# A change to a kernel

A Trainium2 kernel in raw Bass. Each change is traced through the code before it is run; then its result is given, and at the end why.

## The inputs

From the reference program:

~~~python
D_MODEL = 1024
BATCH = 1
SEQ = 256
DEPTH = 4
N_MIXERS = 3
SB_HEADS = 16
SB_HEAD_DIM = D_MODEL // SB_HEADS
SB_BLOCK = 128
SSD_EXPAND = 2
SSD_D_INNER = SSD_EXPAND * D_MODEL
SSD_HEAD_DIM = 64
SSD_HEADS = SSD_D_INNER // SSD_HEAD_DIM
SSD_GROUPS = 8
SSD_HPG = SSD_HEADS // SSD_GROUPS
SSD_STATE = 128
SSD_CONV = 4
SSD_CHUNK = 128
SSD_CONV_DIM = SSD_D_INNER + 2 * SSD_GROUPS * SSD_STATE
SSD_IN_DIM = SSD_D_INNER + SSD_CONV_DIM + SSD_HEADS
SSD_NORM_GROUP = SSD_D_INNER // SSD_GROUPS
SC_WIDTH = 3
D_FF = 2816
RMS_EPS = 1e-6
N_SB_LAYERS = (DEPTH + 2) // 3
N_SSD_LAYERS = (DEPTH + 1) // 3
N_SC_LAYERS = DEPTH // 3
kernel_name = "hybrid_sb_ssd_shortconv_macaron"
_drawn_inputs = setup_inputs
def setup_inputs(seed: int = 0) -> dict:
    key = jax.random.key(seed)
    ks = jax.random.split(key, 24)
    f32 = jnp.float32
    def wn(k, shape, fan_in):
        return jax.random.normal(k, shape, f32) * (fan_in ** -0.5)
    def gain(k, shape):
        return 1.0 + 0.01 * jax.random.normal(k, shape, f32)
    dt0 = jnp.exp(jax.random.uniform(ks[14], (N_SSD_LAYERS, SSD_HEADS), f32)
                  * (np.log(0.1) - np.log(0.001)) + np.log(0.001))
    dt_bias = dt0 + jnp.log(-jnp.expm1(-dt0))
    return {
        "x": jax.random.normal(ks[0], (BATCH, SEQ, D_MODEL), f32),
        "ffn1_norm": gain(ks[1], (DEPTH, D_MODEL)),
        "ffn1_w_gu": wn(ks[2], (DEPTH, D_MODEL, 2 * D_FF), D_MODEL),
        "ffn1_w_down": wn(ks[3], (DEPTH, D_FF, D_MODEL), D_FF),
        "mix_norm": gain(ks[4], (DEPTH, D_MODEL)),
        "ffn2_norm": gain(ks[5], (DEPTH, D_MODEL)),
        "ffn2_w_gu": wn(ks[6], (DEPTH, D_MODEL, 2 * D_FF), D_MODEL),
        "ffn2_w_down": wn(ks[7], (DEPTH, D_FF, D_MODEL), D_FF),
        "sb_w_qkv": wn(ks[8], (N_SB_LAYERS, D_MODEL, 3 * D_MODEL), D_MODEL),
        "sb_w_o": wn(ks[9], (N_SB_LAYERS, D_MODEL, D_MODEL), D_MODEL),
        "ssd_w_in": wn(ks[10], (N_SSD_LAYERS, D_MODEL, SSD_IN_DIM), D_MODEL),
        "ssd_conv_w": wn(ks[11], (N_SSD_LAYERS, SSD_CONV, SSD_CONV_DIM), SSD_CONV),
        "ssd_conv_b": 0.01 * jax.random.normal(ks[12], (N_SSD_LAYERS, SSD_CONV_DIM), f32),
        "ssd_dt_bias": dt_bias,
        "ssd_a_log": jnp.log(jax.random.uniform(ks[15], (N_SSD_LAYERS, SSD_HEADS), f32, 1.0, 16.0)),
        "ssd_d": gain(ks[16], (N_SSD_LAYERS, SSD_HEADS)),
        "ssd_norm": gain(ks[17], (N_SSD_LAYERS, SSD_D_INNER)),
        "ssd_w_out": wn(ks[18], (N_SSD_LAYERS, SSD_D_INNER, D_MODEL), SSD_D_INNER),
        "sc_w_in": wn(ks[19], (N_SC_LAYERS, D_MODEL, 3 * D_MODEL), D_MODEL),
        "sc_conv_w": wn(ks[20], (N_SC_LAYERS, SC_WIDTH, D_MODEL), SC_WIDTH),
        "sc_w_out": wn(ks[21], (N_SC_LAYERS, D_MODEL, D_MODEL), D_MODEL),
        "final_norm": gain(ks[22], (D_MODEL,)),
    }
def setup_inputs(seed=0):
    import zlib
    import numpy as np
    out = dict(_drawn_inputs(seed))
    spreads = {}
    factors = {'ffn1_norm': 5.483,
     'mix_norm': 2.973,
     'ffn2_norm': 7.427,
     'ssd_conv_b': 26.811,
     'ssd_d': 64.0,
     'ssd_norm': 56.256,
     'final_norm': 31.819}
    for name, (base, spread) in spreads.items():
        noise = np.random.default_rng([zlib.crc32(name.encode()), seed]).standard_normal(out[name].shape)
        drawn = base * np.exp(spread * noise) if base else spread * noise
        out[name] = __import__('jax').numpy.asarray(drawn.astype(out[name].dtype))
    for name, factor in factors.items():
        out[name] = (out[name] * factor).astype(out[name].dtype)
    return out
~~~

## The kernel

This version passes the check below. Parts that the changes do not touch are left out, as marked.

~~~python
from contextlib import ExitStack
import concourse.bass as bass
from concourse import mybir
F32 = mybir.dt.float32
F32R = mybir.dt.float32r
ACT = mybir.ActivationFunctionType
ALU = mybir.AluOpType
P = 128
SEQ, D, DFF = 256, 1024, 2816
HALVES = SEQ // P
KD = D // P
NB = D // 512
QUARTERS = NB * HALVES
EPS = 1e-6
HEADS, HEAD_DIM = 16, 64
HEADS_PER_J = 4
SSD_IN, SSD_INNER, SSD_G, SSD_HPG, SSD_P, SSD_N = 6176, 2048, 8, 4, 64, 128
SSD_HEADS = SSD_G * SSD_HPG
SSD_CONV, SSD_CONV_DIM = 4, 4096
SC_W = 3
ARENA = 16000
LOG_EXP_SET = 6
BLOCK = 2048
# ... lines 24 to 30 stand in the diff
    return 1 if UNITS[u] == "H" else 2
def ffn_order():
    order = []
    for u, kind in enumerate(UNITS):
        down = [(u - 1, f"D{j}") for j in range(down_parts(u - 1))] if u else []
        if kind == "P":
            order += [(u, "G0"), (u, "G1")] + down[:1] + [(u, "U0"), (u, "U1")] + down[1:]
        elif kind == "H":
            order += [(u, "H0"), (u, "H1")] + down
        else:
            order += [(u, "B11"), (u, "T1"), (u, "B22")] + down + [(u, "T3"), (u, "B21"), (u, "T2"), (u, "T4")]
    return order + [(len(UNITS) - 1, f"D{j}") for j in range(down_parts(len(UNITS) - 1))]
N_UNITS, N_SUMS = len(UNITS), UNITS.count("S")
FFN_ORDER = ffn_order()
HOME = {"T1": "B11", "T2": "B11", "T3": "B12", "T4": "B21"}
LAST_USE = {"B11": "T2", "B12": "T3", "B22": "T3", "B21": "T4"}
SUM_STEP = {"T1": 1, "T3": 2, "T2": 3, "T4": 4}
FILLERS = (((0,), (1,)), ((), (2,)), ((), (3,)), ((), (4,)))
LAST_FILLERS = ((5,), (6,), (7,))
PHASES = [("ffn", 0, 0), ("attention", 0, 0), ("ffn", 0, 1),
          ("ffn", 1, 0), ("ssd", 1, 0), ("ffn", 1, 1),
          ("ffn", 2, 0), ("conv", 2, 0), ("ffn", 2, 1),
          ("ffn", 3, 0), ("attention", 3, 1), ("ffn", 3, 1)]
BLOCKS = {"ffn": len(FFN_ORDER), "attention": 4 + 8 + 4, "ssd": 1 + 8 + 16 + 8, "conv": 16 + 4}
def build_trunk(nc, x, ffn1_norm, ffn1_w_gu, ffn1_w_down, mix_norm, ffn2_norm, ffn2_w_gu,
                ffn2_w_down, sb_w_qkv, sb_w_o, ssd_w_in, ssd_conv_w, ssd_conv_b, ssd_dt_bias,
                ssd_a_log, ssd_d, ssd_norm, ssd_w_out, sc_w_in, sc_conv_w, sc_w_out, final_norm,
                out):
    base, total = [], 0
    for kind, _, _ in PHASES:
        base.append(total)
        total += BLOCKS[kind]
    base.append(total)
    n_phases = len(PHASES)
    def nth(kind, p):
        return sum(1 for k, _, _ in PHASES[:p] if k == kind)
    def before(p, **per_phase):
        return sum(per_phase.get(k, 0) for k, _, _ in PHASES[:p])
    def rows_before(p):
        return before(p, attention=1, conv=1)
    def raw_base(p):
        return before(p, ssd=3 * SSD_G, conv=2 * KD)
    def chan_base(p):
        return before(p, ssd=4 * SSD_G, conv=KD)
    def tap_base(p):
        return before(p, ssd=3 * 4 * SSD_G, conv=SC_W * KD)
    def tap_count(p, g, c, i):
        return tap_base(p) + 12 * g + 6 * (c // 2) + 2 * (i - 1) + c % 2 + 1
    def src_base(p):
        return before(p, conv=KD)
    def mt_base(p):
        return before(p, attention=4, ssd=SSD_G, conv=KD)
    def mtp_base(p):
        return before(p, attention=4, ssd=SSD_G)
    def ssd_chunk(g, c):
        return (2 * g, 2 * g + 1, SSD_INNER // P + g, SSD_INNER // P + SSD_G + g)[c]
    def sets_beside(i):
        bounds = (0, 0, 2, 5, 9, 12, 16)
        return list(range(bounds[i], bounds[i + 1]))
    def out_blocks(kind):
        return {"attention": (12, 2), "ssd": (25, 4), "conv": (16, 2)}[kind]
    def rows(w, r0, nr, c0, nc_):
        return w[r0:r0 + nr * P, c0:c0 + nc_].rearrange("(k p) c -> p k c", p=P)
    def mixer_block(kind, index, i):
        if kind == "attention":
            wqkv, wo = sb_w_qkv[index], sb_w_o[index]
            if i < 4:
                n, kh = divmod(i, 2)
                return [(0, 512, 4, 512, rows(wqkv, 512 * kh, 4, 2 * D + 512 * n, 512))]
            if i < 12:
                j, kh = divmod(i - 4, 2)
                return [(0, 256, 4, 512, rows(wqkv, 512 * kh, 4, 256 * j, 256)),
                        (256, 256, 4, 512, rows(wqkv, 512 * kh, 4, D + 256 * j, 256))]
            kh, n = divmod(i - 12, NB)
            return [(0, 512, 4, 512, rows(wo, 512 * kh, 4, 512 * n, 512))]
        if kind == "ssd":
            win, wout = ssd_w_in[index], ssd_w_out[index]
            if i == 0:
                return [(0, SSD_HEADS, KD, SSD_HEADS, rows(win, 0, KD, SSD_IN - SSD_HEADS, SSD_HEADS))]
            if i < 9:
                n, kh = divmod(i - 1, 2)
                return [(0, 512, 4, 512, rows(win, 512 * kh, 4, 512 * n, 512))]
            if i < 25:
                g, kh = divmod(i - 9, 2)
                b0 = 2 * SSD_INNER
                return [(0, 256, 4, 512, rows(win, 512 * kh, 4, SSD_INNER + 256 * g, 256)),
                        (256, 128, 4, 512, rows(win, 512 * kh, 4, b0 + P * g, P)),
                        (384, 128, 4, 512, rows(win, 512 * kh, 4, b0 + SSD_G * SSD_N + P * g, P))]
            kq, n = divmod(i - 25, NB)
            return [(0, 512, 4, 512, rows(wout, 512 * kq, 4, 512 * n, 512))]
        win, wout = sc_w_in[index], sc_w_out[index]
        if i < 16:
            j, kh = divmod(i, 2)
            return [(P * s, P, 4, 3 * P, rows(win, 512 * kh, 4, D * c + P * j, P))
                    for s, c in enumerate((1, 2, 0))]
        kh, n = divmod(i - 16, NB)
        return [(0, 512, 4, 512, rows(wout, 512 * kh, 4, 512 * n, 512))]
    def block_columns(n):
        p = max(q for q in range(n_phases) if base[q] <= n)
        kind, i = PHASES[p][0], n - base[p]
        if kind == "ssd" and i == 0:
            return KD * SSD_HEADS
        return 4 * 3 * P if kind == "conv" and i < 16 else BLOCK
    def dmas_of(p, i):
        kind, _, index = PHASES[p]
        if kind != "ffn":
            return len(mixer_block(kind, index, i))
        return 2 if FFN_ORDER[i][1][0] in "HD" else 1
    home, loaded, slot_of, loads = {}, {}, {}, []
    last_in, so_far = [None] * STAGE_SLOTS, [0] * STAGE_SLOTS
    def place(p, i, name, n_dmas):
        n = base[p] + i
        slots = range(SSD_STAGE_SLOTS if PHASES[p][0] == "ssd" else STAGE_SLOTS)
        slot = min(slots, key=lambda q: -1 if last_in[q] is None else last_in[q])
        freed = None if last_in[slot] is None else loads[last_in[slot]][3]
        last_op = n
        if name in LAST_USE:
            last_op = base[p] + FFN_ORDER.index((FFN_ORDER[i][0], LAST_USE[name]))
        last_in[slot] = len(loads)
        so_far[slot] += 16 * n_dmas
        loads.append((p, i, name, last_op, slot, freed))
        return slot, so_far[slot]
    for p, (kind, _, index) in enumerate(PHASES):
        for i in range(BLOCKS[kind]):
            n = base[p] + i
            if kind != "ffn":
                slot_of[n], loaded[n] = place(p, i, None, dmas_of(p, i))
                continue
            u, name = FFN_ORDER[i]
            if name == "T1":
                home[p, u, "B12"] = place(p, i, "B12", 1)
            if name in HOME:
                slot_of[n], loaded[n] = home[p, u, HOME[name]]
            else:
                slot_of[n], loaded[n] = home[p, u, name] = place(p, i, name, dmas_of(p, i))
    def sums_before(f, u):
        return N_SUMS * f + UNITS[:u].count("S")
    def hidden_banks_before(f, u):
        return f * sum(down_parts(v) for v in range(N_UNITS)) + sum(down_parts(v) for v in range(u))
    ctx = ExitStack()
    with ctx:
        ctx.enter_context(nc.allow_non_contiguous_dma(reason="parameter rows"))
        def sb(name, shape, dt=F32):
            return ctx.enter_context(nc.sbuf_tensor(name, shape, dt))
        def sem(name):
            return ctx.enter_context(nc.semaphore(name))
        stage = [sb(f"stage{i}", [P, BLOCK]) for i in range(SSD_STAGE_SLOTS)]
        w_hi = [sb(f"w_hi{i}", [P, BLOCK], F32R) for i in range(SPLIT_SLOTS)]
        w_lo = [sb(f"w_lo{i}", [P, BLOCK], F32R) for i in range(SPLIT_SLOTS)]
        x_res = sb("x_res", [P, HALVES, D])
        xt_hi = sb("xt_hi", [P, KD, SEQ], F32R)
        xt_lo = sb("xt_lo", [P, KD, SEQ], F32R)
        mt_hi = sb("mt_hi", [P, 2 * KD, SEQ], F32R)
        mt_lo = sb("mt_lo", [P, 2 * KD, SEQ], F32R)
        N_NORM, N_TAP = 3 * 4 * KD, SSD_CONV * SSD_CONV_DIM // P
        N_REST = SSD_INNER // P + SSD_CONV_DIM // P + SC_W * KD
        par = sb("par", [P, N_NORM + N_TAP + N_REST])
        ident = sb("ident", [P, P])
        ones = sb("ones", [P, P])
        upper = sb("upper", [P, P])
        neg_lower = sb("neg_lower", [P, P])
        neg_ones = sb("neg_ones", [P, P])
        keep = sb("keep", [P, P])
        bar = sb("bar", [P, P])
        ss = sb("ss", [P, QUARTERS])
        ms = sb("ms", [P, 4])
        rstd = sb("rstd", [P, 2])
        half_rstd = sb("half_rstd", [P, 2])
        rstd_diag = sb("rstd_diag", [P, HALVES, P])
        rstd_row = sb("rstd_row", [P, SEQ])
        neg_half = sb("neg_half", [P, 2])
        arena = sb("arena", [P, ARENA])
        FFN_SLOTS = STAGE_SLOTS - SSD_STAGE_SLOTS
        TOP = ARENA - FFN_SLOTS * BLOCK
        stage += [arena[:, TOP + BLOCK * i:TOP + BLOCK * (i + 1)] for i in range(FFN_SLOTS)]
        used = [0]
        def area(n, fresh=False):
            if fresh:
                used[0] = 0
            v = arena[:, used[0]:used[0] + n]
            used[0] += n
            assert used[0] <= ARENA, used[0]
            return v
        xg = area(QUARTERS * 512, True).rearrange("p (i c) -> p i c", i=QUARTERS)
        xn = area(HALVES * D).rearrange("p (h c) -> p h c", h=HALVES)
# ... lines 216 to 222 stand in the diff
        q_t = area(2 * 2 * SEQ).rearrange("p (b c t) -> p b c t", b=2, c=2)
        k_t = area(2 * 2 * SEQ).rearrange("p (b c t) -> p b c t", b=2, c=2)
        z_abs = area(2 * 384).rearrange("p (b c) -> p b c", b=2)
        z_exp = area(2 * 384).rearrange("p (b c) -> p b c", b=2)
        z_ln = area(2 * 384).rearrange("p (b c) -> p b c", b=2)
        softplus = area(2 * 384).rearrange("p (b c) -> p b c", b=2)
        log_att = area(2 * 384).rearrange("p (b c) -> p b c", b=2)
        att = area(2 * 384).rearrange("p (b c) -> p b c", b=2)
        o_sb = area(2 * 256).rearrange("p (h c) -> p h c", h=2)
        CH = 2 * SSD_HEADS
        seg_rows = nc.dram_tensor("seg_rows", (CH, P), F32).ap()
        decay = area(SSD_G * 2 * SSD_HPG * P, True).rearrange(
            "p (c g r l) -> p c g r l", g=SSD_G, c=2, r=SSD_HPG)
        z_sb = area(HALVES * SSD_INNER).rearrange("p (h c) -> p h c", h=HALVES)
        chan = area(4 * SEQ).rearrange("p (c t) -> p c t", c=4)
        xdt = area(2 * 256).rearrange("p (h c) -> p h c", h=2)
        xd = area(2 * 256).rearrange("p (h c) -> p h c", h=2)
        x_end = area(256)
        h_prev = x_end
        b_tok = area(P)
        cb = area(2 * P).rearrange("p (c l) -> p c l", c=2)
        y_sb = area(2 * 256).rearrange("p (h c) -> p h c", h=2)
        y_sq = area(2 * 256).rearrange("p (h c) -> p h c", h=2)
        c_sb = area(2 * SEQ, True).rearrange("p (b t) -> p b t", b=2)
        ch = area(2 * SEQ).rearrange("p (b t) -> p b t", b=2)
        u_sb = area(2 * SEQ).rearrange("p (b t) -> p b t", b=2)
        bu = area(2 * SEQ).rearrange("p (b t) -> p b t", b=2)
        rstd_squared = area(SEQ)
        dt_bias_bc = sb("dt_bias_bc", [P, SSD_HEADS])
        a_log_bc = sb("a_log_bc", [P, SSD_HEADS])
        d_bc = sb("d_bc", [P, SSD_HEADS])
        dts = sb("dts", [P, 9, CH])
        acum = sb("acum", [P, CH])
        dta_hi = sb("dta_hi", [P, CH], F32R)
        dta_lo = sb("dta_lo", [P, CH], F32R)
        upper_r = sb("upper_r", [P, P], F32R)
        acum_t = sb("acum_t", [CH, P])
        e_off = sb("e_off", [P, SSD_HEADS])
        to_end = sb("to_end", [P, SSD_HEADS])
        yss = sb("yss", [P, 2])
        yms = sb("yms", [P, 4])
        yrstd = sb("yrstd", [P, 2])
        bank = [ctx.enter_context(nc.psum_tensor(f"bank{i}", [P, 512], F32)) for i in range(8)]
        up = bank[4:6]
        tb = bank[6:8]
        def acc(i):
            return bank[i]
        stage_in = [sem(f"stage_in{i}") for i in range(STAGE_SLOTS)]
        hi_done = sem("hi_done")
        lo_done = sem("lo_done")
        block_used = sem("block_used")
        x_in = [sem(f"x_in{n}") for n in range(NB)]
        norms_in = sem("norms_in")
        par_in = sem("par_in")
        bc_in = sem("bc_in")
        gain_in = sem("gain_in")
        out_done = sem("out_done")
        const_zero = sem("const_zero")
        const_done = sem("const_done")
        par_ps = sem("par_ps")
        par_sb = sem("par_sb")
        acc_ready = sem("acc_ready")
        x_updated = sem("x_updated")
        sq_done = sem("sq_done")
        rms_step = sem("rms_step")
        rstd_done = sem("rstd_done")
        diag_done = sem("diag_done")
        ssd_diag = sem("ssd_diag")
        row_ps = sem("row_ps")
        row_done = sem("row_done")
        xn_done = sem("xn_done")
        xt_ps = sem("xt_ps")
        xg_done = sem("xg_done")
        xt_hi_done = sem("xt_hi_done")
        xt_lo_done = sem("xt_lo_done")
        half_done = sem("half_done")
        x_summed = sem("x_summed")
        xs_hi_done = sem("xs_hi_done")
        xs_lo_done = sem("xs_lo_done")
        w_summed = sem("w_summed")
# ... lines 303 to 360 left out
        def _(sp):
# ... lines 362 to 373 left out
            def load(m):
                p, i, name, _, slot, freed = loads[m]
                kind, layer, index = PHASES[p]
                if freed is not None:
                    sp.wait_ge(lo_done, freed + 1)
                    if slot >= SSD_STAGE_SLOTS and freed < base[after_ssd - 1] <= base[p]:
                        sp.wait_ge(mt_lo_done, mt_base(after_ssd))
                dst, done = stage[slot], stage_in[slot]
# ... lines 382 to 400 left out
                kh, half = {"G0": (0, 0), "G1": (1, 0), "U0": (0, 1), "U1": (1, 1),
                            "B11": (0, 0), "B12": (0, 1), "B21": (1, 0), "B22": (1, 1)}[name]
# ... lines 403 to 409 left out
            for m in range(2, len(loads)):
                load(m)
            sp.dma_start(final_gain, final_norm.rearrange("(a d) -> a d", a=1).to_broadcast([P, D])).then_inc(gain_in, 16)
            for h in range(HALVES):
                for n in range(NB):
                    cols = slice(512 * n, 512 * (n + 1))
                    sp.wait_ge(xn_done, NB * h + n + 1)
                    sp.dma_start(out[0, h * P:(h + 1) * P, cols], xn[:, h, cols]).then_inc(out_done, 16)
# ... lines 418 to 487 left out
        def _(act):
# ... lines 489 to 501 left out
            def entry(p):
# ... lines 503 to 517 left out
                if kind is None or kind == "ssd":
# ... lines 519 to 544 left out
            def ffn(p):
# ... lines 546 to 567 left out
                def x_sums_hi():
                    for i in range(4):
                        act.wait_ge(x_summed, 4 * f + i + 1)
                        act.activation(sum_pair(i)[0], x_sum[:, i, :].rearrange("p (k t) -> p k t", k=4),
                                       ACT.Copy).then_inc(xs_hi_done, 1)
                def released(u, name, i):
# ... lines 574 to 579 left out
                    elif name == "B11":
                        part(p1, bank[4], i)
                    elif name == "T1":
                        part(p5, bank[5], i)
                        hidden_hi(u - 1)
                    elif name == "T2":
                        part(p16, bank[4], i)
                    elif name == "D0" and u == N_UNITS - 2:
                        hidden_hi(u + 1)
                def released_by_sums(u, name):
                    if name == "B21":
                        silu_summed(u, 0)
                    elif name == "T4":
# ... lines 593 to 797 left out
        def _(dve):
# ... lines 799 to 816 left out
            def entry(p):
# ... lines 818 to 834 left out
                if kind is not None:
# ... lines 836 to 863 left out
                for h in range(HALVES):
                    for n in range(NB):
                        cols = slice(512 * n, 512 * (n + 1))
                        dve.scalar_tensor_tensor(xn[:, h, cols], x_res[:, h, cols], rstd[:, h:h + 1],
                                                 final_gain[:, cols], ALU.mult, ALU.mult).then_inc(xn_done, 1)
            def ffn(p):
# ... lines 870 to 888 left out
                def weight_sum(u, name):
                    w = lambda b: stage[home[p, u, b][0]][:, :]
                    if name == "T1":
                        dve.wait_ge(stage_in[home[p, u, "B12"][0]], home[p, u, "B12"][1])
                        to, a, b = w("B11"), w("B12"), w("B11")
                    elif name == "T3":
                        to, a, b = w("B12"), w("B22"), w("B12")
                    elif name == "T2":
                        to, a, b = w("B11"), w("B22"), w("B11")
                    else:
                        dve.wait_ge(w_summed, 4 * sums_before(f, u) + SUM_STEP["T2"])
                        to, a, b = w("B21"), w("B21"), w("B11")
                    dve.tensor_tensor(to, a, b, ALU.subtract).then_inc(w_summed, 1)
                def x_sums():
                    for i, (a, b, op) in enumerate(((xg[:, 1, :], xg[:, 3, :], ALU.add),
                                                    (x_sum[:, 0, :], xg[:, 0, :], ALU.subtract),
                                                    (xg[:, 0, :], xg[:, 1, :], ALU.subtract),
                                                    (xg[:, 2, :], x_sum[:, 1, :], ALU.subtract))):
                        if i in (1, 3):
                            dve.wait_ge(x_summed, 4 * f + i)
                        dve.tensor_tensor(x_sum[:, i, :], a, b, op).then_inc(x_summed, 1)
                def x_sums_lo():
                    for i in range(4):
                        dve.wait_ge(xs_hi_done, 4 * f + i + 1)
                        hi, lo = sum_pair(i)
                        dve.tensor_tensor(lo, x_sum[:, i, :].rearrange("p (k t) -> p k t", k=4), hi.bitcast(F32),
                                          ALU.subtract).then_inc(xs_lo_done, 1)
                def released(u, name, i):
# ... lines 917 to 922 left out
                    elif name == "T1":
                        hidden_lo(u - 1)
                        weight_sum(u, "T3")
                    elif name == "T3":
                        dve.wait_ge(block_used, b0 + i + 1)
                        part_sum(u, p57, bank[6][:, :], p5, 2)
                    elif name == "B21":
                        dve.wait_ge(block_used, b0 + i + 1)
                        part_sum(u, sg[:, 0, :], bank[7][:, :], p1, 1)
                    elif name == "T2":
                        part_sum(u, hid[:, 0, :], bank[5][:, :], p16, 3)
                        part_sum(u, hid[:, 1, :], p57, p16, 3)
                    elif name == "T4":
                        dve.wait_ge(block_used, b0 + i + 1)
                        part_sum(u, sg[:, 1, :], bank[6][:, :], p16, 3)
# ... lines 938 to 941 left out
                for i in range(len(FFN_ORDER)):
# ... lines 943 to 948 left out
                    if i + 2 < len(FFN_ORDER):
                        u, name = FFN_ORDER[i + 2]
                        if name == "B11":
                            weight_sum(u, "T1")
                        elif name == "T3":
                            weight_sum(u, "T2")
                        elif name == "B21":
                            weight_sum(u, "T4")
# ... lines 957 to 1166 left out
        def _(pe):
            PASSES = ((0, 0), (0, 1), (1, 0))
            def parts_of(first):
                return (PASSES[:2], PASSES[2:]) if first else (PASSES,)
            def x_stationary(out_, x_, w, passes, start, stop):
                for a, b in passes:
                    mm = pe.matmul(out_, x_[a], w[b], start=start and (a, b) == (0, 0), stop=stop and (a, b) == (1, 0))
                return mm
            def w_stationary(out_, x_, w, passes, start, stop):
                for a, b in passes:
                    mm = pe.matmul(out_, w[b], x_[a], start=start and (a, b) == (0, 0), stop=stop and (a, b) == (1, 0),
                                   skip_group_check=True)
# ... lines 1179 to 1181 left out
            def w_pair(n, c0, cols):
                q = n % SPLIT_SLOTS
                return w_hi[q][:, c0:c0 + cols], w_lo[q][:, c0:c0 + cols]
            def x_pair(k, t0=0, tokens=SEQ):
                return xt_hi[:, k, t0:t0 + tokens], xt_lo[:, k, t0:t0 + tokens]
            def transpose_entry(p, i):
                if p >= n_phases:
                    return
                h, n = i % 2, i // 2
                if p == 0:
                    pe.wait_ge(x_in[n], 16)
                else:
                    pe.wait_ge(x_updated, QUARTERS * (p - 1) + i + 1)
                if i >= 2:
                    pe.wait_ge(xg_done, QUARTERS * p + i - 1)
                if PHASES[p][0] == "ssd":
                    pe.wait_ge(ssd_diag, 2 * nth("ssd", p) + h + 1)
                for k in range(4):
                    xk = x_res[:, h, 512 * n + k * P:512 * n + (k + 1) * P]
                    out_ = tb[i % 2][:, k * P:(k + 1) * P]
                    if PHASES[p][0] == "ssd":
                        mm = pe.matmul(out_, xk, rstd_diag[:, h, :], start=True, stop=True)
                    else:
                        mm = pe.transpose(out_, xk, ident[:, :])
                mm.then_inc(xt_ps, 1)
            def entry_early(p, i):
                if p < n_phases and PHASES[p][0] != "ssd" and i >= 1:
                    transpose_entry(p, i - 1)
            def entry_rest(p):
                if p == 0 or PHASES[p][0] == "ssd":
                    for i in range(QUARTERS - 1):
                        transpose_entry(p, i)
                if PHASES[p][0] == "ssd":
                    entry_last(p)
            def entry_last(p):
                transpose_entry(p, QUARTERS - 1)
            def rstd_to_row(p):
                if rows_before(p) == 0:
                    pe.wait_ge(const_done, 5)
                pe.wait_ge(diag_done, 2 * rows_before(p) + 2)
                pe.wait_ge(xg_done, QUARTERS * (p + 1))
                for h in range(HALVES):
                    mm = pe.matmul(tb[1][:, h * P:(h + 1) * P], ones[:, :], rstd_diag[:, h, :], start=True, stop=True)
                mm.then_inc(row_ps, 1)
            def ffn(p):
                f, b0 = nth("ffn", p), base[p]
                def gate_banks_free(u):
                    if u == 0:
                        return
                    if UNITS[u - 1] == "P":
                        pe.wait_ge(silu_done, 2 * (N_UNITS * f + u))
                    elif UNITS[u - 1] == "H":
                        pe.wait_ge(gated, 2 * (N_UNITS * f + u))
                    else:
                        pe.wait_ge(part_copied, 3 * sums_before(f, u))
                        pe.wait_ge(part_summed, 5 * sums_before(f, u) - 2)
                def up_banks_free(u):
                    if u == 0:
                        pe.wait_ge(xg_done, QUARTERS * (p + 1))
                        if p == 0:
                            pe.wait_ge(par_sb, 2)
                    else:
                        pe.wait_ge(ht_lo_done, hidden_banks_before(f, u))
                def first_block(n, kh):
                    for passes in parts_of(True):
                        for h in range(HALVES):
                            if PASSES[0] in passes:
                                pe.wait_ge(xt_hi_done, QUARTERS * p + 2 * kh + h + 1)
                            else:
                                pe.wait_ge(xt_lo_done, QUARTERS * p + 2 * kh + h + 1)
                            for k in range(4):
                                mm = x_stationary(bank[4 + h][:, :], x_pair(4 * kh + k, h * P, P), w_pair(n, 512 * k, 512),
                                                  passes, start=kh == 0 and k == 0, stop=kh == 1 and k == 3)
                            if kh == 0 and h == 0 and PASSES[0] in passes:
                                entry_last(p)
                    mm.then_inc(block_used, 1)
                def plain_block(n, kh, first_bank):
                    for h in range(HALVES):
                        for k in range(4):
                            mm = x_stationary(bank[first_bank + h][:, :], x_pair(4 * kh + k, h * P, P),
                                              w_pair(n, 512 * k, 512), PASSES,
                                              start=kh == 0 and k == 0, stop=kh == 1 and k == 3)
# ... lines 1264 to 1271 stand in the diff
                def x_sum_part(i):
                    return lambda k: tuple(t[:, k, :] for t in sum_pair(i))
                def down(u, j, n):
                    first, last = u == 0 and j == 0, u == N_UNITS - 1 and j == down_parts(u) - 1
                    pe.wait_ge(ht_lo_done, hidden_banks_before(f, u) + j + 1)
                    for i in range(QUARTERS):
                        h, nb = i % 2, i // 2
                        for c in range(2):
                            t = (slice(None), hidden_at(u) + 2 * j + c, slice(h * P, (h + 1) * P))
                            mm = x_stationary(acc(i)[:, :], (mt_hi[t], mt_lo[t]), w_pair(n, D * c + 512 * nb, 512), PASSES,
                                              start=first and c == 0, stop=last and c == 1)
                        if last and i < 3:
                            mm.then_inc(acc_ready, 1)
                        if i == 3:
                            mm.then_inc(block_used, 1)
                        if last:
                            entry_early(p + 1, i)
                def hidden_transpose(u):
                    pe.wait_ge(gated, 2 * (N_UNITS * f + u + 1))
                    for b in range(down_parts(u)):
                        for c in range(2):
                            for h in range(HALVES):
                                col = P * (2 * b + c)
                                mm = pe.transpose(tb[b][:, c * SEQ + h * P:c * SEQ + (h + 1) * P],
                                                  hid[:, h, col:col + P], ident[:, :])
                        mm.then_inc(ht_ps, 1)
                for i, (u, name) in enumerate(FFN_ORDER):
                    n = b0 + i
                    block_in(n)
                    if name in ("G0", "G1") and u == 0:
                        first_block(n, int(name[1]))
                        if name == "G1" and p == 0:
                            pe.wait_ge(xg_done, QUARTERS)
                            mixer_vectors_to_channels()
                    elif name in ("G0", "G1", "H0", "H1"):
                        if name[1] == "0":
                            gate_banks_free(u)
                        plain_block(n, int(name[1]), 4)
                    elif name in ("U0", "U1"):
                        if name == "U0":
                            up_banks_free(u)
                        plain_block(n, int(name[1]), 6)
                    elif name == "B11":
                        gate_banks_free(u)
                        product(n, bank[4], x_part(0, 0), True, True)
                    elif name == "T1":
                        pe.wait_ge(xs_lo_done, 4 * (f + 1))
                        product(n, bank[5], x_sum_part(0), True, True)
                    elif name == "B22":
                        pe.wait_ge(part_copied, 3 * sums_before(f, u) + 2)
                        product(n, bank[5], x_sum_part(3), False, True)
                    elif name == "T3":
                        up_banks_free(u)
                        product(n, bank[6], x_sum_part(2), True, True)
                    elif name == "B21":
                        product(n, bank[7], x_part(0, 1), True, True)
                    elif name == "T2":
                        product(n, bank[4], x_sum_part(1), False, True)
                    elif name == "T4":
                        pe.wait_ge(part_summed, 5 * sums_before(f, u) + 1)
                        product(n, bank[6], x_part(1, 1), False, True)
                    else:
                        down(u, int(name[1]), n)
                    if name in ("G0", "H0", "T1") and u >= 1:
                        hidden_transpose(u - 1)
                    elif name == "D0" and u == N_UNITS - 2:
                        hidden_transpose(u + 1)
            def out_part(p, kq, nb, h, ks=range(4)):
                kind = PHASES[p][0]
                first, nk = out_blocks(kind)
                n, i = base[p] + first + NB * kq + nb, 2 * nb + h
                if h == 0 and ks[0] == 0:
                    block_in(n)
                    pe.wait_ge(mt_lo_done, mt_base(p) + (4 if kind == "conv" else 2) * (kq + 1))
                for k in ks:
                    t = (slice(None), 4 * kq + k, slice(h * P, (h + 1) * P))
                    mm = x_stationary(acc(i)[:, :], (mt_hi[t], mt_lo[t]), w_pair(n, 512 * k, 512), PASSES,
                                      start=kq == 0 and k == 0, stop=kq == nk - 1 and k == 3)
                if ks[-1] < 3:
                    return
# ... lines 1352 to 1362 left out
            def by_channel(n, kh, c, width, out_, signal, passes=PASSES):
                for k in range(4):
                    mm = w_stationary(out_, x_pair(4 * kh + k), w_pair(n, width * k + P * c, P), passes,
                                      start=kh == 0 and k == 0, stop=kh == 1 and k == 3)
                if signal is not None:
                    mm.then_inc(signal, 1)
            def attention(p):
                a, b0 = nth("attention", p), base[p]
                for nb in range(NB):
                    for kh in range(2):
# ... lines 1373 to 1378 left out
                        for passes in parts_of(nb == 0):
                            if passes == PASSES[2:]:
                                pe.wait_ge(xt_lo_done, QUARTERS * p + 2 * kh + 2)
                            for h in range(HALVES):
                                for k in range(4):
                                    mm = x_stationary(bank[4 + 2 * nb + h][:, :], x_pair(4 * kh + k, h * P, P),
                                                      w_pair(n, 512 * k, 512), passes,
                                                      start=kh == 0 and k == 0, stop=kh == 1 and k == 3)
                                if kh == 1 and h == 0 and PASSES[2] in passes:
                                    mm.then_inc(v_ps, 1)
                                if nb == 0 and kh == 0 and h == 0 and PASSES[0] in passes:
# ... lines 1390 to 1402 left out
                def scores(h):
# ... lines 1404 to 1413 left out
                    pe.matmul(z[:, 0:SEQ], kk[:, 0:P], qq, start=True, stop=True, skip_group_check=True)
                    pe.matmul(z[:, SEQ:SEQ + P], kk[:, P:SEQ], qq[:, P:SEQ], start=False, stop=True,
                              skip_group_check=True).then_inc(z_ps, 1)
                def cumulate(h):
                    pe.wait_ge(sp_done, HEADS * a + h + 1)
                    z, s = up[h % 2], softplus[:, h % 2, :]
                    pe.matmul(z[:, 0:SEQ + P], neg_lower[:, :], s, start=False, stop=True, skip_group_check=True)
                    pe.matmul(z[:, P:SEQ], neg_ones[:, :], s[:, SEQ:SEQ + P], start=False, stop=True,
                              skip_group_check=True).then_inc(cum_ps, 1)
# ... lines 1423 to 1480 left out
            def ssd(p):
                b0 = base[p]
                block_in(b0)
                for h in range(HALVES):
                    for k in range(KD):
                        if h == 0 and k % 4 == 0:
                            pe.wait_ge(xt_lo_done, QUARTERS * p + k // 2 + 2)
                        mm = x_stationary(bank[0][:, SSD_HEADS * h:SSD_HEADS * (h + 1)], x_pair(k, h * P, P),
                                          w_pair(b0, SSD_HEADS * k, SSD_HEADS), PASSES, start=k == 0, stop=k == KD - 1)
                mm.then_inc(block_used, 1)
                for nb in range(4):
                    for kh in range(2):
                        n = b0 + 1 + 2 * nb + kh
                        block_in(n)
                        for h in range(HALVES):
                            if kh == 0 and nb >= 1:
                                pe.wait_ge(zz_done, 2 * (nb - 1) + h + 1)
                            for k in range(4):
                                mm = x_stationary(up[h][:, :], x_pair(4 * kh + k, h * P, P), w_pair(n, 512 * k, 512),
                                                  PASSES, start=kh == 0 and k == 0, stop=kh == 1 and k == 3)
# ... lines 1501 to 1504 left out
                    if nb == 0:
                        pe.wait_ge(dt_dve, 9)
                        pe.wait_ge(dta_split, 3)
                        for part in (dta_hi, dta_lo):
                            pe.matmul(tb[1][:, 0:CH], upper_r[:, :], part[:, :],
                                      start=part is dta_hi, stop=part is dta_lo)
# ... lines 1511 to 1594 left out
            def conv_mixer(p):
                b0 = base[p]
                for j in range(KD):
# ... lines 1598 to 1601 left out
                    for kh in range(2):
# ... lines 1603 to 1606 left out
                        for passes in parts_of(j == 0):
                            if passes == PASSES[2:]:
                                pe.wait_ge(xt_lo_done, QUARTERS * p + 2 * kh + 2)
                            for c in range(3):
                                last = PASSES[2] in passes
# ... lines 1612 to 1614 left out
                                if j == 0 and kh == 0 and c == 0 and PASSES[0] in passes:
# ... lines 1616 to 1652 left out
~~~

## The check

Each version is built for the chip and then run in the instruction-level simulator with its race detector on. The run must end, and the outputs must be finite and agree with the reference within bounds. A version can fail by a data race, a semaphore race, a deadlock, NaN or inf, wrong values, a read of memory that it has not written, or a refusal by the build. The simulator fills memory that was never written with NaN and refuses most reads of bytes that still belong to an earlier tile.

## Change 1, to the kernel above

~~~diff
--- before.py
+++ after.py
@@ -24,7 +24,7 @@
 SPLIT_SLOTS = 3
 STAGE_SLOTS = 5
 SSD_STAGE_SLOTS = 3
-UNITS = "PPPPPH"
+UNITS = "PSPSPH"
 def unit_col(u):
     return sum(256 if kind == "H" else 512 for kind in UNITS[:u])
 def down_parts(u):
@@ -216,7 +216,12 @@
         squares = area(QUARTERS * 512).rearrange("p (i c) -> p i c", i=QUARTERS)
         sg = area(2 * 512).rearrange("p (h c) -> p h c", h=2)
         hid = area(2 * 512).rearrange("p (h c) -> p h c", h=2)
+        p1 = area(512)
+        p5 = area(512)
+        p57 = area(512)
+        p16 = area(512)
         assert used[0] + 3 * P + D <= TOP
+        x_sum = xn.rearrange("p h (s c) -> p (h s) c", s=2)
         par_rows = area(3 * P).rearrange("p (t c) -> p t c", t=3)
         final_gain = area(D)
         v_sb = area(HALVES * D, True).rearrange("p (h c) -> p h c", h=HALVES)
@@ -1264,8 +1269,10 @@
                     mm.then_inc(block_used, 1)
                 def product(n, out_, x_, start, stop):
                     for k in range(4):
-                        mm = x_stationary(out_[:, :], x_(k), w_pair(n, 512 * k, 512), PASSES,
-                                          start=start and k == 0, stop=stop and k == 3)
+                        x, w = x_(k), w_pair(n, 512 * k, 512)
+                        for a, b in PASSES:
+                            mm = pe.matmul(out_[:, :], x[a], w[b], start=start and k == 0 and (a, b) == (0, 0),
+                                           stop=stop and k == 3 and (a, b) == (1, 0), skip_group_check=True)
                     mm.then_inc(block_used, 1)
                 def x_part(h, kh):
                     return lambda k: x_pair(4 * kh + k, h * P, P)
~~~

### Trace

1. The diff, hunk by hunk.
 - Hunk 1: `UNITS = "PSPSPH"` makes units 1 and 3 of each ffn phase into S units. It touches `FFN_ORDER`, `BLOCKS["ffn"]`, `N_SUMS`, the load list, the stage slots and every sum semaphore. `STAGE_SLOTS = 5` stays.
 - Hunk 2: four new arena areas `p1`, `p5`, `p57`, `p16` of 512 columns, and `x_sum`, a view of `xn`. `par_rows` and `final_gain` move up by 2048 columns.
 - Hunk 3: `product` issues the matmuls itself with `skip_group_check=True`, into banks 4 to 7.

2. Widths. Five units of 512 and one of 256 give 2816 = `DFF`. H still comes last, so `down_parts` is 2 everywhere else. The column split closes.

3. Space in the arena: xg 2048, xn 2048, squares 2048, sg 1024, hid 1024 and the new 2048 sum to 10240. The assertion adds 3·128 + 1024 = 1408, giving 11648. TOP = 16000 − 2·2048 = 11904, so 256 columns (1 KiB per partition) remain. The assertion holds. SBUF tensors do not grow, since the arena is fixed.

4. `x_sum`: in `xn`, h has step 1024 and s has step 512, so `(h s)` merges to four rows of step 512. Its writer is `x_sums` on the Vector engine, and `x_sums_hi` reads each row after `x_summed` reaches 4f+i+1. The two dependent rows, i = 1 and 3, wait on `x_summed` 4f+1 and 4f+3. Every row is written before its first read, under this name.

5. Does the algebra hold? Name A11 = xg 0, A21 = xg 1, A12 = xg 2, A22 = xg 3. The rows are S1 = A21+A22, S2 = S1−A11, S3 = A11−A21, S4 = A12−S2. The weight sums are T1 = B12−B11, T3 = B22−B12, T2 = B22−T1, and T4 stored as B21−T2.
 - Bank 4 holds A11·B11, then adds S2·T2. Bank 5 holds S1·T1, then adds S4·B22. Bank 6 holds S3·T3, then adds A22·(B21−T2). Bank 7 holds A12·B21.
 - The four `part_sum` lines for sg 0, hid 0, hid 1 and sg 1 give the four correct blocks of a Winograd product.

6. Is resuming a bank with `start=False` sound? The Trainium skill's PSUM page states that a matmul without first_mm adds where the bit is set, and that Vector and Scalar accesses leave the bits alone. B22 waits `part_copied` 3S+2 before adding to bank 5. T2 comes later on the same queue, so p1 has been copied from bank 4 by then. T4 waits `part_summed` 5S+1, the p57 sum, before adding to bank 6. No other start into these banks falls between. `skip_group_check` covers a group resumed after its stop.

7. Bank reuse after an S unit: `gate_banks_free` waits `part_copied` 3S and `part_summed` 5S−2. The third sum is hid 0, the last reader of bank 5. Banks 6 and 7 wait `ht_lo_done` in `up_banks_free`. That closes.

8. The order for phase 0, base 0, from `ffn_order`: G0 0, G1 1, U0 2, U1 3; then unit 1: B11 4, T1 5, B22 6, D0 7, D1 8, T3 9, B21 10, T2 11, T4 12.

9. Are five stage slots enough for this order? `place` picks `min(slots, key=... last_in[q])`, the slot whose last load is oldest, whatever its last use.
 - m0 to m3: G0, G1, U0, U1 in slots 0, 1, 2, 3.
 - m4: B11 in slot 4. `LAST_USE["B11"]` is T2, so its last_op is 11.
 - m5: B12, placed at T1, slot 0, freed 0. m6: B22, slot 1, freed 1.
 - m7: D0, slot 2, freed 2. m8: D1, slot 3, freed 3.
 - m9: B21. `last_in` is now [5, 6, 7, 8, 4], so the minimum is slot 4, which is B11's. `freed = loads[4][3]` = 11.

10. What does the load of m9 wait for? `sp.wait_ge(lo_done, freed + 1)` is `lo_done` ≥ 12, meaning the low-half splits of operations 0 to 11 are done. Operation 10 is B21 itself. Its `loaded` value is (4, 32): 16 from B11 and 16 from this very DMA. The split lines are left out, but op 10 cannot be split soundly before `stage_in[4]` reaches 32, and the count indexed by operation cannot reach 12 without op 10.

11. Could something else raise `lo_done` to 12, or fill slot 4? `load(m)` runs in order on the SP queue, and m9 is the only load giving slot 4 its second 16. Ops 0 to 9 need loads m0 to m8 or weight sums from slots 4, 0 and 1, so `lo_done` reaches 10. Op 10 waits on SP, SP waits on op 11, and op 11 follows op 10. The cycle closes on every schedule.

12. Does the cycle depend on the first phase's empty slots? For unit 3, the loads B11, B12, B22, D0, D1, B21 are again six in a row with five slots; the oldest is B11, freed at T2. Every S unit repeats it. An ffn phase after an ssd phase may start from another slot state, but phase 0 is met first.

13. Another doubt: B22 is released at T3's split, while `weight_sum(u, "T2")` reads B22 when `FFN_ORDER[i + 2]` is T3. T1 and T4 overwrite blocks in place under the same lookahead, so their splits must already have been issued; `lo_done` of T3 then may precede that read. G1 of unit 2 (m11) would go into slot 1 on that count. SP never gets past m9, so this possible race is not met.

14. Weighing: the algebra, banks and space close. The load of B21 waits for a split that needs B21, at operation 10 of the first phase, on every schedule. The possible B22 race of step 13 is not met. The forecast is a hang, with SP stopped on `lo_done` ≥ 12 and the split of op 10 stopped on `stage_in[4]`.

Verdict before the run: it deadlocks (chance of passing: 4 in 100).

### Result

The version deadlocked.

~~~text
DeadlockException: Deadlock detected!
simulate(): machine quiescent with 55 timeline(s) still parked — deadlock:
  core 0 I-1221: parked on SemWait { wait: SyncWait { sync_type: semaphore, id: 104, ant_name: Some("stage_in4"), wait_mode: sem_ge_imm, wait_value: Some(32), wait_reg: None }, receive_overhead_ns: 4 }
  core 0 I-3891: parked on SemWait { wait: SyncWait { sync_type: semaphore, id: 105, ant_name: Some("hi_done"), wait_mode: sem_ge_imm, wait_value: Some(11), wait_reg: None }, receive_overhead_ns: 7 }
  core 0 I-6983: parked on SemWait { wait: SyncWait { sync_type: semaphore, id: 106, ant_name: Some("lo_done"), wait_mode: sem_ge_imm, wait_value: Some(11), wait_reg: None }, receive_overhead_ns: 29 }
[cut]
~~~

## Trying a fix

Steps 9 to 11 found it: I-1221 waits for `stage_in4` 32, which only B21's load supplies, and that load needs `lo_done` 12; I-3891 and I-6983 wait behind at 11. `place` must rank slots by last use. Step 13's early release of B22 needs mending too. The message is cut.

~~~diff
--- before.py
+++ after.py
@@ -44,5 +44,5 @@
 FFN_ORDER = ffn_order()
 HOME = {"T1": "B11", "T2": "B11", "T3": "B12", "T4": "B21"}
-LAST_USE = {"B11": "T2", "B12": "T3", "B22": "T3", "B21": "T4"}
+LAST_USE = {"B11": "T2", "B12": "T3", "B22": "T2", "B21": "T4"}
 SUM_STEP = {"T1": 1, "T3": 2, "T2": 3, "T4": 4}
 FILLERS = (((0,), (1,)), ((), (2,)), ((), (3,)), ((), (4,)))
@@ -142,5 +142,5 @@
         n = base[p] + i
         slots = range(SSD_STAGE_SLOTS if PHASES[p][0] == "ssd" else STAGE_SLOTS)
-        slot = min(slots, key=lambda q: -1 if last_in[q] is None else last_in[q])
+        slot = min(slots, key=lambda q: -1 if last_in[q] is None else loads[last_in[q]][3])
         freed = None if last_in[slot] is None else loads[last_in[slot]][3]
         last_op = n
~~~

B21 of unit 1 now takes slot 2, freed by D0 at operation 7, so its load waits for `lo_done` 8; unit 3 likewise reuses its D0 slot. Plain blocks keep their order, and no space is added. B22 stays until T2's split, which follows the sum that reads it. The remaining risk is a fault behind the hang, in the left-out split lines or the reused semaphores and views; most of that was traced as closed. Chance of passing: 80 in 100.

The patched version passed the check.

The run confirms that ranking slots by last use cures the hang, in the simulator only, not on a chip. All of the change is kept. The `"B22": "T2"` hunk was not run alone. The try states step 13's early release flatly, but that rests on left-out split lines. The hunk holds B22's slot until T2's split; a wait on `w_summed` in `load` could order that reuse instead.

## Why change 1 failed

A slot may be handed on only by a release that does not need the new block. This rule comes from the code: loads are issued in order and `lo_done` counts operations. In the kernel before the change no block was kept past its own operation, so the oldest load was also the first released.

A chip would hang too: the Trainium skill's page on debugging hangs names unsatisfiable semaphore waits as a cause.

The trace in hindsight. The forecast was right. Steps 9 to 11 decided it, and they hold.

Step 10 leans on the left-out split lines; the parked `stage_in4` wait now supports it. Step 13 infers the split order from lines left out. Its race was never run by itself, since the patched version changed the slot choice and B22's release together. The failing run stopped too early to test the algebra and bank reuse of steps 5 to 7; the patched version ran them to the end and passed.

To carry over. When a change makes some staged blocks live longer than their own operation, check that no load waits for a count that needs the loaded block itself. Choosing the slot that is released first, and not the one loaded first, is one way to get this, and it was enough here.
